# A change to a kernel

A Trainium2 kernel in raw Bass. Each change is traced through the code before it is run; then its result is given, and at the end why.

## The inputs

From the reference program:

~~~python
D_MODEL = 1024
BATCH = 1
SEQ = 128
DEPTH = 2
DEC_BATCH = 1
DEC_SEQ = 256
PAST_LEN = 128
GRID_W = 64
EPS = 1e-6
CONV_CH = 512
CONV_WIDTH = 31
N_Q_HEADS = 8
N_KV_HEADS = 2
Q_PER_KV = N_Q_HEADS // N_KV_HEADS
HEAD_DIM = 128
Q_BLOCK = 128
ROPE_THETA = 10000.0
ATTN_WIDTH = N_Q_HEADS * HEAD_DIM
KV_WIDTH = N_KV_HEADS * HEAD_DIM
IN0_WIDTH = 2 * CONV_CH + ATTN_WIDTH + 2 * KV_WIDTH
OUT0_WIDTH = CONV_CH + ATTN_WIDTH
SPLIT0 = [CONV_CH, 2 * CONV_CH, 2 * CONV_CH + ATTN_WIDTH, 2 * CONV_CH + ATTN_WIDTH + KV_WIDTH]
RET_HEADS = 8
RET_DK = 128
RET_DV = 256
RET_CHUNK = 128
RET_QK_WIDTH = RET_HEADS * RET_DK
RET_V_WIDTH = RET_HEADS * RET_DV
IN1_WIDTH = 2 * RET_QK_WIDTH + 3 * RET_V_WIDTH
SPLIT1 = [RET_QK_WIDTH, 2 * RET_QK_WIDTH, 2 * RET_QK_WIDTH + RET_V_WIDTH, 2 * RET_QK_WIDTH + 2 * RET_V_WIDTH]
N_GROUPS = 4
EXPERTS_PER_GROUP = 4
N_EXPERTS = N_GROUPS * EXPERTS_PER_GROUP
EXPERT_FF = 512
TOP_K = 2
~~~

The reference program's inputs, by name, type and shape:

~~~text
x_prompt: float32 [1, 128, 1024]
x_sample: float32 [1, 256, 1024]
cache_k0: float32 [1, 2, 128, 128]
cache_v0: float32 [1, 2, 128, 128]
state_ret_fwd1: float32 [1, 8, 128, 256]
state_ret_bwd1: float32 [1, 8, 128, 256]
c: float32 [1, 1024]
c_ctx: float32 [1024]
norm_mix_g0: float32 [1024]
mod_w0: float32 [1024, 6144]
mod_b0: float32 [6144]
in_w0: float32 [1024, 2560]
conv_w0: float32 [31, 512]
conv_b0: float32 [512]
conv_norm_g0: float32 [512]
conv_norm_b0: float32 [512]
q_norm_g0: float32 [128]
k_norm_g0: float32 [128]
out_w0: float32 [1536, 1024]
norm_ffn_g0: float32 [1024]
moe_grp_w0: float32 [1024, 4]
moe_grp_b0: float32 [4]
moe_rtr_w0: float32 [4, 1024, 4]
moe_rtr_b0: float32 [4, 4]
moe_w_gate0: float32 [16, 1024, 512]
moe_w_up0: float32 [16, 1024, 512]
moe_w_down0: float32 [16, 512, 1024]
norm_mix_g1: float32 [1024]
mod_w1: float32 [1024, 6144]
mod_b1: float32 [6144]
in_w1: float32 [1024, 8192]
ret_decay_fwd1: float32 [8]
ret_decay_bwd1: float32 [8]
out_w1: float32 [2048, 1024]
norm_ffn_g1: float32 [1024]
moe_grp_w1: float32 [1024, 4]
moe_grp_b1: float32 [4]
moe_rtr_w1: float32 [4, 1024, 4]
moe_rtr_b1: float32 [4, 4]
moe_w_gate1: float32 [16, 1024, 512]
moe_w_up1: float32 [16, 1024, 512]
moe_w_down1: float32 [16, 512, 1024]
final_norm_g: float32 [1024]
~~~

## The kernel

This version passes the check below. Parts that the changes do not touch are left out, as marked.

~~~python
from contextlib import ExitStack
import numpy as np
import concourse.bass as bass
from concourse import mybir
F32 = mybir.dt.float32
I32 = mybir.dt.int32
U32 = mybir.dt.uint32
ALU = mybir.AluOpType
ACT = mybir.ActivationFunctionType
AX = mybir.AxisListType.X
P = 128
D = 1024
KD = D // P
TT = 3
NT = TT * P
SLOT = 4096
NRING = 6
NSLOT = 8
LOW = 9064
CONV = 512
CB = CONV // P
TAPS = 31
PAD = TAPS // 2
MODW, MODS = 2048, 4
# ... lines 25 to 29 left out
QH, KH, HD = 8, 2, 128
HQK = QH + KH
# ... lines 32 to 38 left out
OVS = (NT - CAP) // OVC
OVG = 5
MORE = 10
DIRECT = PAIRS - 2
UROWS = 2 * OVC
# ... lines 44 to 58 stand in the diff
V_RW, V_RB, V_DEC, V_QKG = 280, 600, 640, 656
V_ALL = 912
STEP_CHUNK = {"q": 0, "k": 2, "v": 4, "f": 8, "b": 12}
def plan_retention():
# ... lines 63 to 68 left out
    e += [("A", 0, 0)] + f[0:2] + [("B", 0, 0)] + f[2:4] + [("A", 1, 0)] + f[4:6] + [("C", 0, 0)] + f[6:7]
    e += [("B", 1, 0)] + f[7:9]
    f = jobs("v2", "f2", "b2")
    e += [("A", 2, 0)] + [("C", 1, 0)] + outs(0, 0, 6) + [("B", 2, 0)] + f[0:2] + [("A", 3, 0)] + f[2:4]
# ... lines 73 to 80 left out
RET = plan_retention()
# ... lines 82 to 85 left out
def plan_taps():
    left, order, prior = {}, [], None
# ... lines 88 to 97 left out
STREAM, PLACE = [], []
# ... lines 99 to 112 left out
def plan_stream():
# ... lines 114 to 117 left out
    use = [("mod", 0, c) for c in range(MODS)] + [("in", 0, 0), ("in", 0, 1)]
# ... lines 119 to 121 left out
    first = sorted(set(use), key=use.index)
# ... lines 123 to 134 left out
    for n, (kind, layer, c) in enumerate(seen):
# ... lines 136 to 138 left out
INDEX = {key: i for i, key in enumerate(STREAM)}
USES = [sum(PLACE[j] == PLACE[i] for j in range(i)) for i in range(len(STREAM))]
BEFORE = [max([j for j in range(i) if PLACE[j] == PLACE[i]], default=None) for i in range(len(STREAM))]
JOBS = {}
for _c, _k in ((0, CB), (1, CB), (2, TT), (3, TT), (4, TT)):
    for _t in range(_k):
        JOBS[(0, _c, _t)] = len(JOBS) + 1
for _kind, _s, _t in RET:
    if _kind == "job":
# ... lines 148 to 156 stand in the diff
BACK_BANK = ((2, 3, 4, 7, 5, 6), (2, 3, 4, 7, 0, 1))
FEW_BACK = ((1, 2), (2, 6), (0, 4))
STEPS = ((5, 4, 1), (9, 4, 5))
NORM_BANKS = {1: (6, 0, 2), 3: (6, 4, 2)}
BACK_TO_H = {1: (4, 6, 0), 3: (0, 4, 6)}
def turn_bank(s, t, half):
    if s in NORM_BANKS:
        return NORM_BANKS[s][t] + half
    if s == 0:
        return FIRST_BANKS[half][t]
# ... lines 167 to 172 left out
PAIR_NO = {st: n for n, st in enumerate(STEPS1)}
# ... lines 174 to 182 left out
UNTIL = {e: n for n, e in enumerate(SHARED)}
# ... lines 184 to 189 left out
def backbone_kernel(nc, x_in, cst, par, fgain, cache_k, cache_v, st_in, mod_w, in_w, out_w, w_gate,
                    w_up, w_down, y_out, new_k, new_v, st_out):
    with ExitStack() as ctx:
        def sb(name, shape, dt=F32):
            return ctx.enter_context(nc.sbuf_tensor(name, shape, dt))[:]
        def sem(name):
            return ctx.enter_context(nc.semaphore(name))
        PS = ctx.enter_context(nc.psum_tensor("PS", [P, 8, 512], F32))
        ring = sb("ring", [P, NRING * SLOT])
        x = sb("x", [P, TT, D])
        hT = sb("hT", [P, KD, NT])
        gate_row = sb("gate_row", [P, 2, D])
        C = sb("C", [P, C_ALL])
        V = sb("V", [P, V_ALL])
        cond = sb("cond", [P, KD, 32])
        modc = sb("modc", [P, 2, 48, 2])
        gain = sb("gain", [P, 4, KD, 2])
# ... lines 207 to 216 left out
        def slot(i):
            if i < NRING:
                return ring[:, i * SLOT:(i + 1) * SLOT]
            o = LOW + (i - NRING) * SLOT
            return area[:, o:o + SLOT]
# ... lines 222 to 261 left out
        modrow, qk = a0(2, 512), a0(TT, HQK, HD)
# ... lines 263 to 296 left out
        par_loaded, x_loaded, cache_loaded = sem("par_loaded"), [sem(f"x_loaded{t}") for t in range(TT)], sem("cache_loaded")
        ring_loaded = [sem(f"ring_loaded{i}") for i in range(NSLOT + 1)]
        cond_ready, mod_mm, mod_copied, mod_col_mm, mod_ready, gain_ready = map(sem, (
            "cond_ready", "mod_mm", "mod_copied", "mod_col_mm", "mod_ready", "gain_ready"))
        sumsq, rms, xn_ready, xnT_mm, hT_dve, hT_act, x_ready = map(sem, (
            "sumsq", "rms", "xn_ready", "xnT_mm", "hT_dve", "hT_act", "x_ready"))
        diag_ready, gate_mm, gate_copied, proj_mm, out_slot, out_mm, out_add = map(sem, (
            "diag_ready", "gate_mm", "gate_copied", "proj_mm", "out_slot", "out_mm", "out_add"))
        sig_done, glu_done, qk_copied, qk_sq, qk_rms, qk_ready, qkT_mm, qkT_copied = map(sem, (
            "sig_done", "glu_done", "qk_copied", "qk_sq", "qk_rms", "qk_ready", "qkT_mm", "qkT_copied"))
        s_mm, s_max, exp_done, pr_ready, prT_mm, prT_copied, o_mm, o_copied, kv_out = map(sem, (
            "s_mm", "s_max", "exp_done", "pr_ready", "prT_mm", "prT_copied", "o_mm", "o_copied", "kv_out"))
        pad_zero, conv_pool, conv_dve, ln_mm, ln_var, ln_std, z_ready, zT_mm, aT_ready = map(sem, (
            "pad_zero", "conv_pool", "conv_dve", "ln_mm", "ln_var", "ln_std", "z_ready", "zT_mm", "aT_ready"))
        router_part, router_copied = sem("router_part"), sem("router_copied")
        router_mm, route_d, route_e, mem_ready, rank_mm, counts_ready, hback_mm, h_copied = map(sem, (
            "router_mm", "route_d", "route_e", "mem_ready", "rank_mm", "counts_ready", "hback_mm", "h_copied"))
        sel_ready, idx_mm, idx_ready, h_stored, gath_mm, gath_copied, egate_mm, eup_mm, silu_done, hid_ready = map(sem, (
            "sel_ready", "idx_mm", "idx_ready", "h_stored", "gath_mm", "gath_copied", "egate_mm", "eup_mm", "silu_done",
            "hid_ready"))
        hidT_mm, hidT_copied, down_mm, y_copied, pair_stored, rows_ready, y1_scaled = map(sem, (
# ... lines 318 to 323 stand in the diff
        prod_copied = sem("prod_copied")
        yd_filled, combined, selw_ready, selT_mm, selT_copied, y_gated, scat_mm, x_added = map(sem, (
            "yd_filled", "combined", "selw_ready", "selT_mm", "selT_copied", "y_gated", "scat_mm", "x_added"))
        g_loaded = [sem("g_loaded0"), sem("g_loaded1")]
        y1_back, y2_back = ([sem(f"y{i}_back{t}") for t in range(TT)] for i in (1, 2))
        expert_free = [sem("gate_free"), sem("up_free"), sem("down_free")]
        gate_half, up_half, down_half = map(sem, ("gate_half", "up_half", "down_half"))
        ov_pe, ov_act, ov_dve, ov_key, ov_stored = map(sem, ("ov_pe", "ov_act", "ov_dve", "ov_key", "ov_stored"))
        ov_picks = sem("ov_picks")
        dec_ready, mask_exp, mask_ready, job_copied, rope_done, turn_mm, turn_copied = map(sem, (
            "dec_ready", "mask_exp", "mask_ready", "job_copied", "rope_done", "turn_mm", "turn_copied"))
        kd_ready, rA_mm, smask_ready, st1_ready, rB_mm, yr_ready, yr_sq, yr_rms, mix_ready = map(sem, (
            "kd_ready", "rA_mm", "smask_ready", "st1_ready", "rB_mm", "yr_ready", "yr_sq", "yr_rms", "mix_ready"))
        mixT_mm, mixT_copied, stout_ready, state_out = map(sem, ("mixT_mm", "mixT_copied", "stout_ready", "state_out"))
        st_loaded = [sem("st_loaded0"), sem("st_loaded1")]
        y_ready, y_stored, fg_loaded = sem("y_ready"), sem("y_stored"), sem("fg_loaded")
        dve_chain, pool_chain = sem("dve_chain"), sem("pool_chain")
        def target(step):
            part = int(step[1])
# ... lines 343 to 345 left out
        def need(eng, s, value):
            if not isinstance(value, int) or value > 0:
                eng.wait_ge(s, value)
# ... lines 349 to 352 left out
        def arrived(eng, i):
            eng.wait_ge(ring_loaded[PLACE[i]], (32 if PLACE[i] == APART else 16) * (USES[i] + 1))
        def wslot(i):
            kind, _, c = STREAM[i]
            wide = kind == "out" or (kind == "moe" and c % 6 >= 4)
            return slot(PLACE[i]).rearrange("p (k n) -> p k n", n=MODW if kind == "mod" else D if wide else 512)
        def released(eng, i):
            kind, l, c = STREAM[i]
            if kind == "mod":
                eng.wait_ge(mod_mm, 12 * l + c + 1)
            elif kind == "in":
                eng.wait_ge(proj_mm, JOBS[(l, c, CB - 1 if l == 0 and c < 2 else TT - 1)])
# ... lines 365 to 373 left out
        def _(sp):
            def fill(i, src):
                sp.dma_start(slot(PLACE[i]), src).then_inc(ring_loaded[PLACE[i]], 16)
# ... lines 377 to 381 left out
            def kept(l, k):
                if l == 0 and k == 5:
                    sp.wait_ge(out_slot, 2)
                elif l == 0 and k > 5:
                    sp.wait_ge(o_mm, 2 * TT)
                    sp.wait_ge(kv_out, 64)
                    sp.wait_ge(conv_pool, 1)
                elif l == 1 and k == SUMS:
                    sp.wait_ge(proj_mm, LAST_JOB)
                    sp.wait_ge(sums_done, 6 * len(STEPS1) - 4)
                elif l == 1 and k == 4:
                    sp.wait_ge(mix_ready, 6)
                    sp.wait_ge(rB_mm, TT * 6)
                elif l == 1 and k == 6:
                    sp.wait_ge(rA_mm, 3 * RH)
                    sp.wait_ge(smask_ready, RH)
                    sp.wait_ge(kd_ready, RH)
                elif l == 1 and k > 4:
                    sp.wait_ge(rB_mm, TT * RH)
# ... lines 401 to 413 stand in the diff
                        src = mod_w[l][c]
                    elif kind == "in":
                        src = in_w[l][c if l == 0 else STEP_CHUNK[c[0]] + int(c[1])]
                    else:
                        src = out_w[l][c]
                    if PLACE[i] == TERMS and l == 1 and kind == "out":
                        sp.wait_ge(proj_mm, LAST_JOB)
                    fill(i, src)
                else:
                    if c == 0:
                        sp.wait_ge(x_ready, TT * (2 * l + 1))
                        for half, dst in enumerate((gate_row, G)):
                            sp.dma_start(dst.rearrange("p a b -> p (a b)"), expert(l, c)[:, half * 2 * D:(half + 1) * 2 * D]
                                         ).then_inc(ring_loaded[APART], 16)
                        continue
                    if c <= NSLOT:
                        kept(l, PLACE[i])
                    free(i)
                    fill(i, expert(l, c))
            sp.wait_ge(expert_free[2], 4 * PAIRS - 2)
            sp.dma_start(fg, fgain).then_inc(fg_loaded, 16)
            for t in range(TT):
                sp.wait_ge(y_ready, t + 1)
                sp.dma_start(y_out[t * P:(t + 1) * P, :], h[:, t, :]).then_inc(y_stored, 16)
# ... lines 438 to 445 stand in the diff
                                   C[:, C_SEL8:C_SEL8 + 8], start=True, stop=True)
                mm.then_inc(mod_col_mm, 1)
            def modulation(l, chunks):
                for c in chunks:
                    g, part = 3 * l + c // MODS, c % MODS
# ... lines 451 to 457 stand in the diff
                                           wslot(i)[:, kk, j * 512:j * 512 + 512], start=part == 0 and kk == 0,
                                           stop=part == MODS - 1 and kk == 1)
# ... lines 460 to 466 stand in the diff
                    turn_tile(s, t)
                if s:
                    pe.wait_ge(hT_dve, TT * s + 2)
                    pe.wait_ge(hT_act, TT * s + 2)
                    back_to_h(s, 0)
                    pe.wait_ge(hT_dve, TT * s + 4)
                    pe.wait_ge(hT_act, TT * s + 4)
            def turn_tile(s, t):
                pe.wait_ge(xn_ready, TT * s + t + 1)
                for half in range(2):
                    if t == 2 and s == 2:
                        pe.wait_ge(hT_dve, TT * s + 2)
# ... lines 479 to 481 left out
                    mm.then_inc(xnT_mm, 1)
            def back_to_h(s, t):
                for half in range(2):
                    for i in range(4):
                        mm = pe.transpose(PS[:, BACK_TO_H[s][t] + half, i * P:(i + 1) * P], hT[:, 4 * half + i, cols(t)], ident)
                    mm.then_inc(hback_mm, 1)
            def gate_rows(s, banks, chunks=range(2)):
                for c in chunks:
                    pe.wait_ge(diag_ready, 2 * s + c + 1)
                    for half in range(2):
# ... lines 492 to 513 stand in the diff
                if n < 3:
                    pe.wait_ge(glu_done if n else sig_done, n + 1)
                else:
                    pe.wait_ge(qk_copied, n - 2)
                project(lambda k: hT[:, k, cols(n % TT)], lambda k: wslot(i)[:, k, :], PS[:, n % 3, :]).then_inc(proj_mm, 1)
                if n == 0:
                    pe.wait_ge(sig_done, CB)
                for _, l, c in MODS_BEHIND[n]:
                    modulation(l, [c])
# ... lines 523 to 543 left out
            pe.wait_ge(glu_done, CB)
            pe.wait_ge(gate_copied, 4)
            pe.wait_ge(qkT_copied, 3 * TT)
            for u in range(TT * QH + 3):
# ... lines 548 to 563 left out
                if u >= 3:
# ... lines 565 to 570 left out
                    for i, kt in enumerate(tiles):
                        mm = pe.matmul(PS[:, 7, (w % 4) * P:(w % 4 + 1) * P],
                                       vv[:, kt, hd // QPK, :], prT[:, w % 2, i * P:(i + 1) * P],
                                       start=i == 0, stop=i == len(tiles) - 1)
                    if w % 4 == 3:
                        mm.then_inc(o_mm, 1)
# ... lines 577 to 583 stand in the diff
                for b in range(CB):
                    mm = pe.transpose(PS[:, 6 + t % 2, b * P:(b + 1) * P], cv[:, b, TOKCOL[t]:TOKCOL[t] + P], ident)
                mm.then_inc(ln_mm, 1)
            def conv_back(t):
# ... lines 588 to 590 left out
                for b in range(CB):
                    mm = pe.transpose(PS[:, (7, 6, 7)[t], b * P:(b + 1) * P], z[:, t, b * P:(b + 1) * P], ident)
                mm.then_inc(zT_mm, 1)
            def out0(n):
                i = INDEX[("out", 0, (1, 2, 0)[n])]
                arrived(pe, i)
                for t in range(TT):
                    if n == 2:
                        pe.wait_ge(aT_ready, t + 1)
                    for half in range(2):
                        for k in range(4):
                            lhs = aT[:, k, cols(t)] if n == 2 else oT[:, 4 * n + k, cols(t)]
# ... lines 603 to 859 left out
            for ev in RET:
# ... lines 861 to 864 left out
                if kind == "job" and ev not in UNTIL:
                    w, m = wslot(INDEX[("in", 1, a)]), PAIR_NO[a]
                    first, second, third = (UNTIL[("prod", a, i)] for i in range(3))
                    if b == 1:
                        bank_free(first)
                        product(first, 0, lambda k: hT[:, k, cols(1)], lambda k: w[:, k, 0:HALF])
                        product(first, 1, lambda k: hT[:, 4 + k, cols(1)], lambda k: w[:, 4 + k, 0:HALF]).then_inc(prod_mm, 1)
# ... lines 872 to 877 left out
                        product(first, 0, lambda k: hsum[:, 2, k, :], lambda k: term[:, 2, k, :]).then_inc(proj_mm, 1)
                    else:
                        pe.wait_ge(term_ready, 4 * m + 4)
                        product(second, 1, lambda k: hT[:, 4 + k, cols(2)], lambda k: term[:, 3, k, :]).then_inc(prod_mm, 1)
# ... lines 882 to 884 left out
                        mm.then_inc(proj_mm, 1)
                elif kind == "job":
                    i = INDEX[("in", 1, a)]
                    arrived(pe, i)
                    if a == "q0":
# ... lines 890 to 893 left out
                        pe.wait_ge(hT_dve, 2 * TT + 2 + b)
                        pe.wait_ge(hT_act, 2 * TT + 2 + b)
                    project(lambda k: hT[:, k, cols(b)], lambda k: wslot(i)[:, k, :], PS[:, n % 3, :]).then_inc(proj_mm, 1)
# ... lines 897 to 953 left out
                elif kind == "C":
# ... lines 955 to 959 left out
                            mm = pe.transpose(PS[:, 6 + t // 2, (t % 2 * 2 + i) * P:(t % 2 * 2 + i + 1) * P],
                                              mix[:, t, i * P:(i + 1) * P], ident)
                        if t:
                            mm.then_inc(mixT_mm, 1)
# ... lines 964 to 975 stand in the diff
            def norm_stats(s, t):
                if s and t == 0:
                    preload(ACT.Sqrt)
                if s == 0:
                    act.wait_ge(x_loaded[t], 16)
# ... lines 981 to 984 left out
                act.activation(stat[:, 4 + t:5 + t], stat[:, t:t + 1], ACT.Sqrt, bias=eps, scale=1.0 / D).then_inc(rms, 1)
            def last_stats(s):
# ... lines 987 to 990 left out
                act.activation(stat[:, 13:14], stat[:, 12:13], ACT.Identity, bias=eps, scale=1.0 / D).then_inc(half_sq, 1)
                act.wait_ge(x_ready, TT * s)
                act.activation(xn[:, 2, 512:D], x[:, 2, 512:D], ACT.Square, accum_out=stat[:, 2:3]).then_inc(sumsq, 1)
                act.wait_ge(half_sq, 2 * l + 2)
                act.wait_ge(sumsq, TT * s + 3)
                act.activation(stat[:, 6:7], stat[:, 2:3], ACT.Sqrt, bias=stat[:, 13:14], scale=1.0 / D).then_inc(rms, 1)
# ... lines 997 to 1003 stand in the diff
                                       bias=modc[:, l, shift + k, cnd(t):cnd(t) + 1], scale=gain[:, s, k, cnd(t):cnd(t) + 1])
                a.then_inc(hT_act, 1)
            def norm(s):
                for t in range(2):
                    norm_stats(s, t)
                if s == 2:
                    norm_evac(s, 0)
                if s % 2:
                    last_stats(s)
                else:
# ... lines 1014 to 1025 stand in the diff
                                   ACT.Identity, bias=modc[:, 0, k, 1:2], scale=gain[:, 0, k, 1:2]).then_inc(hT_act, 1)
            def gate_copies(s, banks, rows=range(4)):
                for i in rows:
                    act.wait_ge(gate_mm, 4 * s + i + 1)
                    act.activation(gate_row[:, i // 2, (i % 2) * 512:(i % 2) * 512 + 512],
                                   PS[:, banks[i % len(banks)], :], ACT.Copy).then_inc(gate_copied, 1)
            act.sem_inc(ov_stored, 16)
            act.wait_ge(par_loaded, 32)
# ... lines 1034 to 1048 stand in the diff
            for n in range(3 * TT):
                c, t = n // TT, n % TT
                heads = range(4 * c, 4 * c + 4) if c < 2 else range(QH, HQK)
                r = 16 + 4 * (n % 2)
                if n == 3 * TT - 1:
                    gate_copies(0, (3, 4), range(2))
                act.wait_ge(proj_mm, JOBS[(0, 2 + c, t)])
# ... lines 1056 to 1059 left out
                if c == 2:
                    act.activation(vv[:, (0, 2, 3)[t], :, :].rearrange("p a b -> p (a b)"), PS[:, n % 3, KH * HD:512], ACT.Copy)
                act.wait_ge(qk_sq, n + 1)
                act.activation(stat[:, r:r + len(heads)], stat[:, r + 8:r + 8 + len(heads)], ACT.Sqrt, bias=eps,
                               scale=1.0 / HD).then_inc(qk_rms, 1)
                act.wait_ge(qk_inv, n + 1)
                for i, hd in enumerate(heads):
                    a = act.activation(qk[:, t, hd, :], PS[:, n % 3, i * HD:(i + 1) * HD], ACT.Copy,
                                       scale=stat[:, r + i:r + i + 1])
# ... lines 1069 to 1091 left out
            for u in range(TT * QH + 3):
                if u < TT * QH:
# ... lines 1094 to 1096 left out
                    act.activation(pr[:, u % 3, 0:n], PS[:, 3 + u % 2, 0:n], ACT.Exp, bias=stat[:, 46 + u % 2:47 + u % 2],
                                   scale=HD ** -0.5, accum_out=stat[:, 48 + u % 2:49 + u % 2]).then_inc(exp_done, 1)
                    if u % 3 == 0:
                        mod_copies(1, [MODS + u // 3])
                if 2 <= u < TT * QH + 2:
# ... lines 1102 to 1104 left out
                    act.activation(prT[:, w % 2, 0:n], PS[:, 5 + w % 2, 0:n], ACT.Copy).then_inc(prT_copied, 1)
                if u >= 3 and (u - 3) % 4 == 3:
                    g = (u - 3) // 4
                    act.wait_ge(o_mm, g + 1)
                    act.activation(oT[:, 4 * (g % 2):4 * (g % 2) + 4, cols(g // 2)],
                                   PS[:, 7, :].rearrange("p (a b) -> p a b", a=4),
                                   ACT.Copy).then_inc(o_copied, 1)
            for t in range(TT):
                act.wait_ge(ln_var, t + 1)
                act.activation(stat[:, 58 + t % 2:59 + t % 2], stat[:, 57:58], ACT.Sqrt, bias=eps).then_inc(ln_std, 1)
            act.wait_ge(rest_loaded, 32)
            for t in range(TT):
                act.wait_ge(zT_mm, t + 1)
                for b in range(CB):
                    a = act.activation(aT[:, b, cols(t)], PS[:, (7, 6, 7)[t], b * P:(b + 1) * P], ACT.Silu,
                                       bias=V[:, V_CNB + b:V_CNB + b + 1], scale=V[:, V_CNG + b:V_CNG + b + 1])
                a.then_inc(aT_ready, 1)
            def experts(l):
# ... lines 1123 to 1125 left out
                act.activation(parts.rearrange("p a b -> p (a b)"), PS[:, 3, 0:NT], ACT.Copy).then_inc(router_copied, 1)
                for i in range(6):
                    act.wait_ge(hback_mm, 6 * l + i + 1)
                    act.activation(h[:, i // 2, (i % 2) * 512:(i % 2) * 512 + 512], PS[:, BACK_TO_H[s][i // 2] + i % 2, :],
                                   ACT.Copy).then_inc(h_copied, 1)
# ... lines 1131 to 1139 left out
                def gathered(p, half):
                    act.wait_ge(gath_mm, 2 * (base + p) + half + 1)
                    act.activation(gT[:, 4 * half:4 * half + 4, :].rearrange("p a b -> p (a b)"), PS[:, 2 + half, :],
                                   ACT.Copy).then_inc(gath_copied, 1)
                def store(src, at, landed):
                    act.dma_start(yd[bass.ds(at, P), :], src).then_inc(landed, 16)
                def unit(p, a, b, at, stored, n, bound):
                    act.wait_ge(ov_pe, a + 1)
                    act.activation(gT_few.rearrange("p a b -> p (a b)"), PS[:, 2, :], ACT.Copy).then_inc(ov_act, 1)
# ... lines 1149 to 1158 left out
                    act.activation(hidT[:, 0:2, :].rearrange("p a b -> p (a b)"), PS[:, 4, 0:HALF], ACT.Copy).then_inc(ov_act, 1)
                    if p < DIRECT:
                        act.wait_ge(ov_pe, a + 5)
                        act.wait_ge(ov_stored, stored)
                        act.activation(y_ov[:, 0:512], PS[:, 5, :], ACT.Copy).then_inc(ov_act, 1)
# ... lines 1164 to 1170 left out
                def scale_back(t):
                    act.wait_ge(y1_back[t], 16 * (l + 1))
                    act.activation(y1[l][t], y1[l][t], ACT.Identity, scale=there[:, 0, t:t + 1]).then_inc(y1_scaled, 1)
                def pair(p):
# ... lines 1175 to 1197 left out
                    if direct:
                        act.wait_ge(selT_mm, d + 1)
                        act.activation(selT.rearrange("p a b -> p (a b)"), PS[:, 7, 0:NT], ACT.Copy).then_inc(selT_copied, 1)
                    act.wait_ge(hidT_mm, g + 1)
                    act.activation(hidT.rearrange("p a b -> p (a b)"), PS[:, 4, :], ACT.Copy).then_inc(hidT_copied, 1)
# ... lines 1203 to 1211 left out
                    else:
                        need(act, pair_stored, 16 * (DIRECT * l + p))
                        for half in range(2):
                            act.wait_ge(down_mm, 2 * g + half + 1)
                            act.activation(ysb[:, half * 512:half * 512 + 512], PS[:, 5 + half, :],
                                           ACT.Copy).then_inc(y_copied, 1)
# ... lines 1218 to 1261 left out
            def copy_products(a):
                n, part = PAIR_NO[a], int(a[1])
# ... lines 1264 to 1273 left out
                act.activation(products, PS[:, UNTIL[("prod", a, 0)] % 3, :], ACT.Copy).then_inc(prod_copied, 1)
                act.wait_ge(proj_mm, JOBS[(1, a, 1)])
                act.activation(target(a)[:, 1024 + HALF:1536], PS[:, UNTIL[("prod", a, 0)] % 3, 0:HALF],
                               ACT.Copy).then_inc(prod_copied, 1)
            load_state(0)
            load_state(1)
            act.activation(dec[:, 4, :], V[:, V_DEC:V_DEC + 16], ACT.Exp).then_inc(dec_ready, 1)
            act.wait_ge(dec_ready, 2)
            lgam = dec[:, 4, :]
            for d in range(2):
                for h0, pc in ((0, (0, 1)[d]), (1, (2, 3)[d])):
                    act.activation(dec[:, h0, d * RH:(d + 1) * RH], lgam[:, d * RH:(d + 1) * RH], ACT.Exp,
                                   scale=C[:, C_POS + pc:C_POS + pc + 1])
            act.activation(dec[:, 2, :], lgam, ACT.Exp, scale=float(P)).then_inc(dec_ready, 1)
# ... lines 1288 to 1293 left out
            for ev in RET:
# ... lines 1295 to 1301 left out
                elif kind == "job" and ev in COPY_NO:
                    act.wait_ge(proj_mm, JOBS[(1, a, b)])
                    bank, part = UNTIL[ev] % 3, int(a[1])
# ... lines 1305 to 1318 left out
                    act.activation(dst[:, b, :], PS[:, bank, :],
                                   ACT.Silu if a[0] in "fb" else ACT.Copy).then_inc(job_copied, 1)
                elif kind == "gate":
                    gate_copies(2, [3, 4, 5, 6])
                elif kind == "turn":
                    for t in range(TT):
                        for j, dst in enumerate((q1T, k1T)):
                            act.wait_ge(turn_mm, 6 * a + 2 * t + j + 1)
                            act.activation(dst[:, :, cols(t)], PS[:, 3 + j, :].rearrange("p (a b) -> p a b", a=4),
                                           ACT.Copy, scale=DK ** -0.5 if j else 1.0).then_inc(turn_copied, 1)
                elif kind == "A":
                    act.wait_ge(rA_mm, 3 * a + 2)
                    need(act, state_out, 32 * a)
                    act.activation(stout.rearrange("p a b -> p (a b)"), PS[:, 4, :], ACT.Copy).then_inc(stout_ready, 1)
# ... lines 1333 to 1335 left out
                elif kind == "B":
# ... lines 1337 to 1346 left out
                    act.activation(stat[:, 24:30], stat[:, 16:22], ACT.Sqrt, bias=eps, scale=1.0 / DV).then_inc(yr_rms, 1)
                elif kind == "C":
# ... lines 1349 to 1357 left out
                    act.activation(mixT[:, o:o + 2, cols(2)], PS[:, 7, 0:2 * P].rearrange("p (a b) -> p a b", a=2),
                                   ACT.Copy).then_inc(mixT_copied, 1)
# ... lines 1360 to 1368 left out
        def _(pool):
            pool.memset(cond, 0.0).then_inc(cond_ready, 1)
            pool.memset(apad, 0.0).then_inc(pad_zero, 1)
            pool.wait_ge(rest_loaded, 32)
            pool.wait_ge(glu_done, CB)
# ... lines 1374 to 1405 left out
            for i in range(MORE):
                pool.dma_start(yd[(DIRECT + i) * P:(DIRECT + i + 1) * P, :], C[:, 0:D]).then_inc(yd_filled, 16)
# ... lines 1408 to 1414 left out
            for a in range(RH):
# ... lines 1416 to 1419 left out
                for i, (t, d) in enumerate(((0, 0), (0, 1), (1, 0), (2, 1))):
# ... lines 1421 to 1426 left out
        def _(dve):
            links = [0]
            def mark(ins):
                links[0] += 1
                ins.then_inc(dve_chain, 1)
# ... lines 1432 to 1446 stand in the diff
                                                 V[:, V_NG + 8 * s:V_NG + 8 * s + 8].unsqueeze(2).to_broadcast([P, KD, 2]),
# ... lines 1448 to 1454 stand in the diff
                if s == 4 and t == 0:
                    dve.wait_ge(fg_loaded, 16)
                if s < 4:
                    dve.tensor_scalar(xn[:, t, :], x[:, t, :], stat[:, 8 + t:9 + t], None, ALU.mult).then_inc(xn_ready, 1)
# ... lines 1459 to 1461 left out
            def norm(s, ahead=0):
                l, shift = s // 2, 24 * (s % 2)
                def evac(t):
                    dve.wait_ge(xnT_mm, 2 * (TT * s + t) + 1)
                    for k in range(4):
                        i = dve.tensor_scalar(hT[:, k, cols(t)], PS[:, turn_bank(s, t, 0), k * P:(k + 1) * P],
                                              gain[:, s, k, cnd(t):cnd(t) + 1], modc[:, l, shift + k, cnd(t):cnd(t) + 1],
                                              ALU.mult, ALU.add)
                    i.then_inc(hT_dve, 1)
                for t in range(ahead, 2):
                    scaled(s, t)
                evac(0)
                scaled(s, 2)
# ... lines 1475 to 1490 stand in the diff
                    dve.tensor_tensor(diags[s][:, c, :, :], ident.unsqueeze(1).to_broadcast([P, KD, P]),
                                      modc[:, l, piece:piece + KD, c].unsqueeze(2).to_broadcast([P, KD, P]),
                                      ALU.mult).then_inc(diag_ready, 1)
            def rope(a, b, src, heads, cos, sin):
                sin = sin.rearrange("p (x y j) -> p x y j", x=2, y=2)
                dve.tensor_tensor(a, src, cos.unsqueeze(1).to_broadcast([P, heads, P]), ALU.mult)
                for x in range(2):
                    s4 = src[:, :, 64 * x:64 * x + 64].rearrange("p h (y j) -> p h y j", y=2)
                    b4 = b[:, :, 64 * x:64 * x + 64].rearrange("p h (y j) -> p h y j", y=2)
                    for y in range(2):
                        i = dve.tensor_tensor(b4[:, :, y, :], s4[:, :, 1 - y, :],
                                              sin[:, x, y, :].unsqueeze(1).to_broadcast([P, heads, 32]), ALU.mult)
# ... lines 1503 to 1538 left out
            for b in range(CB):
                dve.wait_ge(sig_done, b + 1)
                dve.wait_ge(proj_mm, JOBS[(0, 0, b)])
# ... lines 1542 to 1596 left out
            for i in range(6):
# ... lines 1598 to 1601 left out
                part = tm[:, o:o + 512]
# ... lines 1603 to 1612 left out
            def experts(l):
# ... lines 1614 to 1643 left out
                dve.tensor_tensor(mem.rearrange("p t (g e) -> p t g e", g=NG), oh.unsqueeze(3).to_broadcast(t44),
                                  o1.unsqueeze(2).to_broadcast(t44), ALU.mult).then_inc(mem_ready, 1)
# ... lines 1646 to 1855 left out
            dve.wait_ge(hT_dve, 2 * TT + 4)
            dve.wait_ge(hT_act, 2 * TT + 4)
# ... lines 1858 to 1869 left out
            def roped(ev):
# ... lines 1871 to 1873 left out
                rope(rtmp[:, 0, :].rearrange("p (a b) -> p a b", a=4), rtmp[:, 1, :].rearrange("p (a b) -> p a b", a=4),
                     src, 4, C[:, C_COS + P * (b - 1):C_COS + P * b],
                     C[:, C_SIN + P * (b - 1):C_SIN + P * b]).then_inc(rope_done, 1)
            def pair_sums(a, b):
                m = PAIR_NO[a]
                if b == 0:
# ... lines 1880 to 1882 left out
                    if m:
                        dve.wait_ge(proj_mm, JOBS[(1, STEPS1[m - 1], 2)])
# ... lines 1885 to 1905 left out
                dve.wait_ge(proj_mm, JOBS[(1, a, 2)])
# ... lines 1907 to 1913 left out
            order = list(RET)
# ... lines 1915 to 1995 left out
def shape_constants():
# ... lines 1997 to 2004 left out
    c[:, C_MF:C_MF + P] = i[None, :] >= i[:, None]
    c[:, C_MB:C_MB + P] = i[:, None] >= i[None, :]
# ... lines 2007 to 2011 left out
    for t in range(2):
        for a in range(2):
            for y in range(2):
                o = P * t + 64 * a + 32 * y
                c[:, C_COS + o:C_COS + o + 32] = cos[a, t * P:(t + 1) * P]
                c[:, C_SIN + o:C_SIN + o + 32] = sin[a, t * P:(t + 1) * P] * (-1 if y == 0 else 1)
# ... lines 2018 to 2023 stand in the diff
    c[:, C_POS + 2] = P - 1 - i
    c[:, C_POS + 3] = i
    c[:, C_EPS] = EPS
    for t in range(TT):
        c[:, C_TOK + t] = t * P + i
    c[:, C_E64:C_E64 + NE] = np.arange(NE) * CAP - 1
    c[:, C_DESC:C_DESC + 4] = np.arange(4, 0, -1)
    c[:, C_EARLIER:C_EARLIER + 16] = np.tril(np.ones((4, 4)), -1).reshape(-1)
    c[:, C_STEP:C_STEP + OVS] = CAP + np.arange(OVS) * OVC
    c[:, C_LAND:C_LAND + 2 * OVS] = OVC
    c[:, C_LAND] = CAP
    c[:, C_TRI:C_TRI + PAIRS * PAIRS] = np.tril(np.ones((PAIRS, PAIRS)), -1).reshape(-1)
    return c
def kernel(**inputs):
# ... lines 2038 to 2042 left out
    def chunks(v):
        return v.reshape(-1, P).T
    rows = [chunks(a["mod_b0"]), chunks(a["mod_b1"])]
# ... lines 2046 to 2057 left out
    def given(name, v):
        arrays[name] = _np.ascontiguousarray(v)
        return nc.dram_tensor(name, v.shape, _mybir.dt.from_np(v.dtype), kind="ExternalInput").ap()
    def made(name, shape):
        return nc.dram_tensor(name, shape, _mybir.dt.from_np(_np.dtype("float32")), kind="ExternalOutput").ap()
    xs = _np.concatenate([a["x_prompt"][0], a["x_sample"][0]])
    args = [given("x_in", xs), given("cst", shape_constants()), given("par", _np.concatenate(rows, axis=1)),
            given("fgain", _np.broadcast_to(a["final_norm_g"], (P, D))),
            given("cache_k", a["cache_k0"][0]), given("cache_v", a["cache_v0"][0]),
            [given("st_f", a["state_ret_fwd1"][0]), given("st_b", a["state_ret_bwd1"][0])]]
    def slots(w, rows, columns):
        r, n = w.shape[0] // rows, w.shape[1] // columns
        w = w.reshape(r, rows // P, P, n, columns).transpose(3, 0, 2, 1, 4)
        return w.reshape(n * r, P, rows // P * columns)
# ... lines 2072 to 2078 stand in the diff
    args += [made("y_out", (NT, D)), made("new_k", (KH, P, HD)), made("new_v", (KH, P, HD)),
             [made("new_st_f", (RH, DK, DV)), made("new_st_b", (RH, DK, DV))]]
    backbone_kernel(nc, *args)
    r = _run(nc, [arrays], core_ids=[0]).results[0]
    y = r["y_out"]
    return (y[None, 0:P], y[None, P:NT], r["new_k"][None], r["new_v"][None], r["new_st_f"][None], r["new_st_b"][None])
~~~

## The check

Each version is built for the chip and then run in the instruction-level simulator with its race detector on. The run must end, and the outputs must be finite and agree with the reference within bounds. A version can fail by a data race, a semaphore race, a deadlock, NaN or inf, wrong values, a read of memory that it has not written, or a refusal by the build. The simulator fills memory that was never written with NaN and refuses most reads of bytes that still belong to an earlier tile. The race detector takes semaphore waits and drains, with what follows from them, as order. Queue order serves between TensorE's matmuls and transposes, except in the row-tile case below; on another engine it does not order a compute instruction's write after an earlier compute instruction's read, whatever the distance. It also counts as data races, when nothing orders them, two engines on one PSUM bank and 32-partition quadrant, reads included; two matmuls from different row tiles of one tiling mode into one bank and quadrant; and two Pool instructions in which different Q7 cores both read or both write the same 16 partitions, the cores being counted from each operand's start partition. A wait on an engine's compute instruction covers its earlier compute instructions. Most reads of SBUF or PSUM bytes last written under another tensor's name are refused, padding included.

## Change 1, to the kernel above

~~~diff
--- before.py
+++ after.py
@@ -44,15 +44,15 @@
 YROWS = (DIRECT + MORE) * P
 EPS = 1e-6
 BIG = 1e30
-C_ID, C_SEL8, C_EPS = 0, 128, 136
-C_EARLY = 138
-C_ONE, C_IOTA, C_UPPER = 138, 266, 330
-C_DF, C_DB, C_MF, C_MB = 458, 586, 714, 842
-C_COS, C_SIN = 970, 1226
-C_POS, C_SEL20 = 1482, 1486
-C_TOK, C_E64, C_STEP, C_LAND, C_TRI = 1506, 1509, 1525, 1535, 1555
-C_DESC, C_EARLIER = 1619, 1623
-C_ALL = 1639
+C_ID, C_SEL8, C_EPS, C_SEL4 = 0, 128, 136, 138
+C_EARLY = 142
+C_ONE, C_IOTA, C_UPPER = 142, 270, 334
+C_DF, C_DB, C_MF, C_MB = 462, 590, 718, 846
+C_COS, C_SIN = 974, 1230
+C_POS, C_SEL20 = 1486, 1490
+C_TOK, C_E64, C_STEP, C_LAND, C_TRI = 1510, 1513, 1529, 1539, 1559
+C_DESC, C_EARLIER = 1623, 1627
+C_ALL = 1643
 V_MODB, V_NG, V_COND = 0, 96, 128
 V_EARLY = 144
 V_CB, V_CNG, V_CNB, V_CW = 144, 148, 152, 156
@@ -148,9 +148,10 @@
         JOBS[(1, _s, _t)] = len(JOBS) + 1
 JOBS0 = 2 * CB + 3 * TT
 MOD_COLS = (5, 0)
+FIRST_MOD, FIRST_COLS = 6, 0
 def mod_bank(g):
     return 6 + g % 2 if g < 4 else 1 + g % 2
-FIRST_BANKS = ((4, 0, 1), (7, 2, 3))
+FIRST_BANKS = ((1, 2, 3), (7, 4, 5))
 GLU_BANK = ((6, 1, 2, 3), (0, 4, 5, 7))
 SECOND_BANKS = ((5, 6), (3, 4), (7, 5))
 BACK = ((0, 0), (1, 0), (0, 1), (2, 0), (1, 1), (2, 1))
@@ -318,6 +319,7 @@
             "hidT_mm", "hidT_copied", "down_mm", "y_copied", "pair_stored", "rows_ready", "y1_scaled"))
         early_ready = sem("early_ready")
         rest_loaded = sem("rest_loaded")
+        in_half = sem("in_half")
         half_ready, half_sq = sem("half_ready"), sem("half_sq")
         qk_inv = sem("qk_inv")
         hsum_ready, term_ready, prod_mm, sums_done = map(sem, ("hsum_ready", "term_ready", "prod_mm", "sums_done"))
@@ -401,13 +403,16 @@
                     sp.wait_ge(yr_sq, RH)
             sp.dma_start(V[:, 0:V_EARLY], par[:, 0:V_EARLY]).then_inc(par_loaded, 16)
             sp.dma_start(C[:, 0:C_EARLY], cst[:, 0:C_EARLY]).then_inc(par_loaded, 16)
+            for t in range(TT):
+                sp.dma_start(x[:, t, :], x_in[t * P:(t + 1) * P, :]).then_inc(x_loaded[t], 16)
             for i, (kind, l, c) in enumerate(STREAM):
-                if i == MODS + 1:
+                if i == 2:
+                    sp.dma_start(slot(PLACE[MODS])[:, 0:SLOT // 2], in_w[0][0][:, 0:SLOT // 2]).then_inc(in_half, 16)
+                if i == MODS:
+                    sp.dma_start(slot(PLACE[i])[:, SLOT // 2:], in_w[0][0][:, SLOT // 2:]).then_inc(ring_loaded[PLACE[i]], 16)
                     sp.dma_start(V[:, V_EARLY:], par[:, V_EARLY:]).then_inc(rest_loaded, 16)
                     sp.dma_start(C[:, C_EARLY:], cst[:, C_EARLY:]).then_inc(rest_loaded, 16)
-                if i == 2:
-                    for t in range(TT):
-                        sp.dma_start(x[:, t, :], x_in[t * P:(t + 1) * P, :]).then_inc(x_loaded[t], 16)
+                    continue
                 if kind != "moe":
                     free(i)
                     if kind == "mod":
@@ -438,8 +443,27 @@
             sp.wait_ge(y_stored, 16 * TT)
         @block.tensor
         def _(pe):
+            def first_modulation(h, part):
+                i = INDEX[("mod", 0, 2 * h + part)]
+                arrived(pe, i)
+                if h and part == 0:
+                    pe.wait_ge(mod_copied, 1)
+                w = slot(PLACE[i]).rearrange("p (k b n) -> p k b n", k=4, b=2)
+                for kk in range(4):
+                    for b in range(2):
+                        j = 2 * b + kk % 2
+                        mm = pe.matmul(PS[32 * j:32 * j + 32, FIRST_MOD, :], cond[:, 4 * part + kk, :], w[:, kk, b, :],
+                                       start=part == 0 and kk < 2, stop=part == 1 and kk >= 2)
+                mm.then_inc(mod_mm, 1)
+            def first_columns(h):
+                pe.wait_ge(mod_copied, h + 1)
+                for i in range(4):
+                    o = 16 * h + 4 * i
+                    mm = pe.matmul(PS[:, FIRST_COLS, o:o + 4], modrow[:, 1 - h, i * P:(i + 1) * P],
+                                   C[:, C_SEL4:C_SEL4 + 4], start=True, stop=True)
+                mm.then_inc(mod_col_mm, 1)
             def columns(l, g):
-                pe.wait_ge(mod_copied, g + 1)
+                pe.wait_ge(mod_copied, g + 2)
                 for i in range(4):
                     o = ((g % 3) * 4 + i) * 8
                     mm = pe.matmul(PS[:, MOD_COLS[l], o:o + 8], modrow[:, g % 2, i * P:(i + 1) * P],
@@ -451,7 +475,7 @@
                     i = INDEX[("mod", l, c)]
                     arrived(pe, i)
                     if part == 0:
-                        need(pe, mod_copied, g - 1)
+                        need(pe, mod_copied, g if g > 1 else 0)
                     for kk in range(2):
                         for j in range(4):
                             mm = pe.matmul(PS[32 * j:32 * j + 32, mod_bank(g), :], cond[:, 2 * part + kk, :],
@@ -460,7 +484,7 @@
                     mm.then_inc(mod_mm, 1)
                     if part == 0 and c and (l, c) != (0, MODS):
                         columns(l, g - 1)
-                if (l, chunks[-1]) in ((1, 11), (0, MODS - 1)):
+                if (l, chunks[-1]) == (1, 11):
                     columns(l, g)
             def norm_turn(s):
                 for t in range(TT):
@@ -492,22 +516,37 @@
                         pe.matmul(PS[:, banks[2 * c + half], :], ones,
                                   diags[s][:, c, 4 * half:4 * half + 4, :].rearrange("p a b -> p (a b)"),
                                   start=True, stop=True).then_inc(gate_mm, 1)
-            def project(lhs, rhs, out, order=range(KD), first=False):
-                for n, k in enumerate(order):
-                    if first:
-                        pe.wait_ge(hT_dve if k < 4 else hT_act, k % 4 + 1)
-                    mm = pe.matmul(out, lhs(k), rhs(k), start=n == 0, stop=n == KD - 1)
+            def project(lhs, rhs, out, ks=range(KD)):
+                for k in ks:
+                    mm = pe.matmul(out, lhs(k), rhs(k), start=k == 0, stop=k == KD - 1)
                 return mm
+            def glu_part(c, b, ks=range(KD)):
+                i = INDEX[("in", 0, c)]
+                return project(lambda k: wslot(i)[:, k, b * P:(b + 1) * P], lambda k: hT[:, k, :], PS[:, GLU_BANK[c][b], 0:NT], ks)
             pe.wait_ge(cond_ready, 2)
-            modulation(0, range(2))
+            first_modulation(0, 0)
             norm_turn(0)
-            modulation(0, range(2, MODS))
-            for c in range(2):
-                i = INDEX[("in", 0, c)]
-                arrived(pe, i)
-                for b in range(CB):
-                    project(lambda k: wslot(i)[:, k, b * P:(b + 1) * P], lambda k: hT[:, k, :], PS[:, GLU_BANK[c][b], 0:NT],
-                            (0, 4, 1, 5, 2, 6, 3, 7), c == 0 and b == 0).then_inc(proj_mm, 1)
+            first_modulation(0, 1)
+            first_columns(0)
+            pe.wait_ge(in_half, 16)
+            pe.wait_ge(hT_dve, 2)
+            pe.wait_ge(hT_act, 2)
+            for b in (1, 2):
+                glu_part(0, b, range(4))
+            first_modulation(1, 0)
+            first_modulation(1, 1)
+            glu_part(0, 3, range(2))
+            first_columns(1)
+            glu_part(0, 3, range(2, 4))
+            glu_part(0, 0, range(4))
+            arrived(pe, INDEX[("in", 0, 0)])
+            pe.wait_ge(hT_dve, 4)
+            pe.wait_ge(hT_act, 4)
+            for b in range(CB):
+                glu_part(0, b, range(4, KD)).then_inc(proj_mm, 1)
+            arrived(pe, INDEX[("in", 0, 1)])
+            for b in range(CB):
+                glu_part(1, b).then_inc(proj_mm, 1)
             for n in range(3 * TT):
                 i = INDEX[("in", 0, 2 + n // TT)]
                 arrived(pe, i)
@@ -577,7 +616,7 @@
             pe.wait_ge(conv_dve, 1)
             pe.wait_ge(conv_pool, 1)
             pe.wait_ge(o_copied, 2 * TT)
-            pe.wait_ge(mod_ready, 4)
+            pe.wait_ge(mod_ready, 5)
             def conv_tokens(t):
                 if t == 2:
                     pe.wait_ge(z_ready, 1)
@@ -964,12 +1003,15 @@
             experts(1)
         @block.scalar
         def _(act):
+            def first_copy(h):
+                act.wait_ge(mod_mm, 2 * h + 2)
+                act.activation(modrow[:, 1 - h, :], PS[:, FIRST_MOD, :], ACT.Copy).then_inc(mod_copied, 1)
             def mod_copies(l, chunks):
                 for c in chunks:
                     if c % MODS == MODS - 1:
                         g = 3 * l + c // MODS
                         act.wait_ge(mod_mm, 12 * l + c + 1)
-                        need(act, mod_col_mm, g - 1)
+                        act.wait_ge(mod_col_mm, g)
                         act.activation(modrow[:, g % 2, :], PS[:, mod_bank(g), :], ACT.Copy).then_inc(mod_copied, 1)
             def preload(func):
                 act.activation(stat[:, 62:63], eps, func)
@@ -997,7 +1039,7 @@
             def norm_evac(s, t):
                 l, shift = s // 2, 24 * (s % 2)
                 act.wait_ge(xnT_mm, 2 * (TT * s + t) + 2)
-                act.wait_ge(gain_ready, (1, 2, 3, 3)[s])
+                act.wait_ge(gain_ready, (2, 3, 4, 4)[s])
                 for i in range(4):
                     k = 4 + i
                     a = act.activation(hT[:, k, cols(t)], PS[:, turn_bank(s, t, 1), i * P:(i + 1) * P], ACT.Identity,
@@ -1014,12 +1056,12 @@
                     norm_stats(s, 2)
                 for t in range(s == 2, TT):
                     norm_evac(s, t)
-            def first_evac():
-                b = FIRST_BANKS[1]
+            def first_evac(h):
+                b = FIRST_BANKS[h]
                 act.wait_ge(xnT_mm, 2 * TT)
-                act.wait_ge(gain_ready, 1)
-                for i in range(4):
-                    k, c = 4 + i, slice(i * P, (i + 1) * P)
+                act.wait_ge(gain_ready, h + 1)
+                for i in (2, 3):
+                    k, c = 4 * h + i, slice(i * P, (i + 1) * P)
                     act.activation(hT[:, k, 0:P], PS[:, b[0], c], ACT.Identity, bias=modc[:, 0, k, 0:1],
                                    scale=gain[:, 0, k, 0:1])
                     act.activation(hT[:, k, P:NT].rearrange("p (a b) -> p a b", a=2), PS[:, b[1]:b[2] + 1, c],
@@ -1034,15 +1076,14 @@
             act.wait_ge(cond_ready, 1)
             act.activation(cond[:, :, 0:2], V[:, V_COND:V_COND + 16].rearrange("p (k c) -> p k c", c=2),
                            ACT.Silu).then_inc(cond_ready, 1)
-            mod_copies(0, range(1))
             for i in range(KH):
                 act.dma_start(kc[:, i, :], cache_k[i]).then_inc(cache_loaded, 16)
                 act.dma_start(vv[:, 1, i, :], cache_v[i]).then_inc(cache_loaded, 16)
-            mod_copies(0, range(1, 2))
             for t in range(TT):
                 norm_stats(0, t)
-            mod_copies(0, range(2, 4))
-            first_evac()
+            for part in range(2):
+                first_copy(part)
+                first_evac(part)
             for b in range(CB):
                 act.wait_ge(proj_mm, JOBS[(0, 1, b)])
                 act.activation(sig[:, b, :], PS[:, GLU_BANK[1][b], 0:NT], ACT.Sigmoid).then_inc(sig_done, 1)
@@ -1432,15 +1473,28 @@
                 return links[0]
             def link(ins):
                 dve.wait_ge(dve_chain, mark(ins))
+            def first_columns(h):
+                def blocks(v, names):
+                    return v.rearrange(f"p (b h i) {names} -> p h b i {names}", b=2, h=2)[:, h]
+                dve.wait_ge(mod_col_mm, h + 1)
+                dve.tensor_tensor(blocks(modc[:, 0, 0:16, :], "c"),
+                                  PS[:, FIRST_COLS, 16 * h:16 * h + 16].rearrange("p (i b c) -> p b i c", i=4, b=2),
+                                  blocks(V[:, V_MODB:V_MODB + 16], "").unsqueeze(3).to_broadcast([P, 2, 4, 2]),
+                                  ALU.add).then_inc(mod_ready, 1)
+                dve.wait_ge(mod_ready, h + 1)
+                dve.scalar_tensor_tensor(gain[:, 0, 4 * h:4 * h + 4, :], modc[:, 0, KD + 4 * h:KD + 4 * h + 4, :], 1.0,
+                                         V[:, V_NG + 4 * h:V_NG + 4 * h + 4].unsqueeze(2).to_broadcast([P, 4, 2]),
+                                         ALU.add, ALU.mult).then_inc(gain_ready, 1)
+                dve.wait_ge(gain_ready, h + 1)
             def mod_columns(l, n, a, b, sites):
-                dve.wait_ge(mod_col_mm, (1, 2, 3, 6)[n])
+                dve.wait_ge(mod_col_mm, (2, 3, 4, 7)[n])
                 for g in range(a // 2, b // 2):
                     i = dve.tensor_tensor(modc[:, l, 16 * g:16 * g + 16, :].rearrange("p (j i) c -> p j i c", j=4),
                                           PS[:, MOD_COLS[l], 32 * g:32 * g + 32].rearrange("p (i j c) -> p j i c", i=4, j=4),
                                           V[:, V_MODB + 48 * l + 16 * g:V_MODB + 48 * l + 16 * g + 16].rearrange(
                                               "p (j i) -> p j i", j=4).unsqueeze(3).to_broadcast([P, 4, 4, 2]), ALU.add)
                 i.then_inc(mod_ready, 1)
-                dve.wait_ge(mod_ready, n + 1)
+                dve.wait_ge(mod_ready, n + 2)
                 for s in sites:
                     scale = KD * (1 + 3 * (s % 2))
                     j = dve.scalar_tensor_tensor(gain[:, s, :, :], modc[:, l, scale:scale + KD, :], 1.0,
@@ -1448,7 +1502,7 @@
                                                  ALU.add, ALU.mult)
                 if sites:
                     j.then_inc(gain_ready, 1)
-                    dve.wait_ge(gain_ready, n + (n == 0))
+                    dve.wait_ge(gain_ready, n + 1)
             def scaled(s, t):
                 dve.wait_ge(rms, TT * s + t + 1)
                 link(dve.reciprocal(stat[:, 8 + t:9 + t], stat[:, 4 + t:5 + t]))
@@ -1475,16 +1529,17 @@
                 evac(1)
                 evac(2)
             def first_norm():
-                b = FIRST_BANKS[0]
                 for t in range(TT):
                     scaled(0, t)
-                mod_columns(0, 0, 0, 2, [0])
-                dve.wait_ge(xnT_mm, 2 * TT - 1)
-                for k in range(4):
-                    c = slice(k * P, (k + 1) * P)
-                    dve.tensor_scalar(hT[:, k, 0:P], PS[:, b[0], c], gain[:, 0, k, 0:1], modc[:, 0, k, 0:1], ALU.mult, ALU.add)
-                    dve.tensor_scalar(hT[:, k, P:NT].rearrange("p (a b) -> p a b", a=2), PS[:, b[1]:b[2] + 1, c],
-                                      gain[:, 0, k, 1:2], modc[:, 0, k, 1:2], ALU.mult, ALU.add).then_inc(hT_dve, 1)
+                for part in range(2):
+                    b = FIRST_BANKS[part]
+                    first_columns(part)
+                    dve.wait_ge(xnT_mm, 2 * TT)
+                    for i in range(2):
+                        k, c = 4 * part + i, slice(i * P, (i + 1) * P)
+                        dve.tensor_scalar(hT[:, k, 0:P], PS[:, b[0], c], gain[:, 0, k, 0:1], modc[:, 0, k, 0:1], ALU.mult, ALU.add)
+                        dve.tensor_scalar(hT[:, k, P:NT].rearrange("p (a b) -> p a b", a=2), PS[:, b[1]:b[2] + 1, c],
+                                          gain[:, 0, k, 1:2], modc[:, 0, k, 1:2], ALU.mult, ALU.add).then_inc(hT_dve, 1)
             def gate_diag(s, chunks=range(2)):
                 l, piece = s // 2, 16 + 24 * (s % 2)
                 for c in chunks:
@@ -2018,6 +2073,8 @@
     for j in range(4):
         c[32 * j, C_SEL8 + 2 * j] = 1
         c[32 * j + 1, C_SEL8 + 2 * j + 1] = 1
+        c[32 * j, C_SEL4 + j // 2 * 2] = 1
+        c[32 * j + 1, C_SEL4 + j // 2 * 2 + 1] = 1
         c[32 * j:32 * j + 20, C_SEL20:C_SEL20 + 20] = np.eye(20)
     c[:, C_POS] = i + 1
     c[:, C_POS + 1] = P - i
@@ -2072,7 +2129,13 @@
     def pair_halves(w, k, columns):
         w = w.reshape(PAIRS, 2, 2, k, P, columns).transpose(0, 2, 4, 1, 3, 5)
         return w.reshape(2 * PAIRS, P, 2 * k * columns)
-    for n, rows, columns in (("mod_w", 256, 2048), ("in_w", D, 512), ("out_w", 512, D)):
+    def first_modulation(w):
+        w = w[:, 0:2 * D].reshape(2, 4, P, 2, 2, 512).transpose(4, 0, 2, 1, 3, 5)
+        return w.reshape(MODS, P, 4 * D)
+    mods = [slots(a[f"mod_w{l}"], 256, 2048) for l in range(2)]
+    mods[0] = _np.concatenate([first_modulation(a["mod_w0"]), mods[0][MODS:]])
+    args.append([given(f"mod_w{l}", mods[l]) for l in range(2)])
+    for n, rows, columns in (("in_w", D, 512), ("out_w", 512, D)):
         args.append([given(f"{n}{l}", slots(a[f"{n}{l}"], rows, columns)) for l in range(2)])
     for n, rows, columns in (("moe_w_gate", D, FF), ("moe_w_up", D, FF), ("moe_w_down", FF, D)):
         args.append([given(f"{n}{l}", pair_halves(a[f"{n}{l}"], rows // (2 * P), columns)) for l in range(2)])
~~~

### Trace

1. The hunks in order.
   - Constants: `C_SEL4` takes columns 138..141 and later offsets move by 4, so `C_ALL` becomes 1643.
   - `FIRST_MOD` is bank 6, `FIRST_COLS` is bank 0, and `FIRST_BANKS` becomes ((1,2,3),(7,4,5)).
   - New semaphore `in_half`.
   - SP queue: `x` is loaded ahead of the stream; the first `in` chunk comes in two halves, one on `in_half` and one on its ring semaphore.
   - PE: `first_modulation`, `first_columns`; `mod_copied` thresholds move by one; `project` takes `ks`; `glu_part` splits the GLU products.
   - `mod_ready` threshold 4 becomes 5.
   - ACT: `first_copy(h)`, a new `mod_col_mm` wait, `gain_ready` thresholds, and `first_evac(h)` over blocks 2 and 3.
   - DVE: `first_columns(h)`, shifted thresholds, and `first_norm` over blocks 0 and 1 of each half.
   - Host: `C_SEL4` rows and a new layout for the first four `mod_w0` chunks.

2. First modulation arithmetic. The host array has shape (h, part, P, kk, b, 512). For h=0, part=0, `w[:, kk, b, :]` holds rows 128*kk and columns 1024*b + 512*h, which matches `cond[:, 4 * part + kk, :]`. Quadrant j = 2b + kk%2: for b=0, kk=0 and 2 go to quadrant 0, kk=1 and 3 to quadrant 1. `start=part == 0 and kk < 2` is the first write of each quadrant, and `stop` falls on its last. Does one start clear another group's bits? The Trainium skill's PSUM page makes the clear per bank and written quadrant, and each output is exactly one quadrant. It closes. `C_SEL4 + j // 2 * 2` adds quadrants 0,1 into columns 0,1 and quadrants 2,3 into columns 2,3, as the split sum needs.

3. Columns back to `modc`. `o = 16 * h + 4 * i` stores (i, b, c), and DVE reads `"p (i b c) -> p b i c"`. The destination `"p (b h i) c"` with [:, h] is piece 8b + 4h + i. The column 1024b + 512h + 128i is that same piece. The gain of half h uses pieces `KD + 4 * h` onwards, just written and waited for with `mod_ready, h + 1`. Values agree.

4. `modrow` reuse. h=0 uses row 1, h=1 row 0. Then g=1 uses row 1 and waits `mod_col_mm` at least 1, which is the first reader done. g=2 uses row 0 and waits 2; g=3 uses row 1 and waits 3, after columns of g=1. `columns` waits `g + 2`: two first copies plus g=1 is 3. All agree.

5. Shifted thresholds. `mod_col_mm` (2,3,4,7): two first columns, then g=1 gives 3 and g=2 gives 4. `mod_ready` is 2 after the first part, so n=1 ends at 3, n + 2. `gain_ready` is 2 after the first part; n=2 gives 3 and n=3 gives 4, if n=1 has no sites (its call is left out). `(2, 3, 4, 4)[s]` agrees with that.

6. SP stream. At i=2 the first half goes to `slot(PLACE[MODS])`; `STREAM[MODS]` is ("in", 0, 0) according to the printed start of `use`. At i=4 the second half gives 16 on the ring semaphore, and `continue` avoids a second fill. PE waits `in_half` before k=0..3 and `arrived` before k=4..7; with 512 columns per k, SLOT//2 is exactly four k. This closes.

7. Can this prologue deadlock? PE runs mod(0,0), the turns, mod(0,1), then waits `mod_copied` 1, which ACT posts after `mod_mm` 2. `first_columns(0)` posts `mod_col_mm` 1; DVE posts `gain_ready` 1; DVE and ACT each post two `hT` increments; PE passes its waits for 2. Then mod(1,0) and mod(1,1) give `mod_mm` 4, ACT makes copy 2, and `first_columns(1)` follows. No cycle.

8. PE reuse of banks. `first_columns(1)` writes bank 0 after DVE read its first half: PE already waited `hT_dve` 2, later than that read on DVE. Banks 1 to 3 are taken by `glu_part(0, ...)` after both `hT` waits for 2. Bank 6 is taken by `glu_part(0, 0, range(4))` after `mod_copied` 2. Banks 0, 4, 5 and 7 are taken after both waits for 4. PE against its readers is ordered.

9. What of the two readers against each other? In the old code DVE read `FIRST_BANKS[0]` = 4, 0, 1 and ACT read `FIRST_BANKS[1]` = 7, 2, 3, so the engines never shared a bank. Now ACT has `b = FIRST_BANKS[h]` and `for i in (2, 3)`, reading `PS[:, b[0], c]`. DVE has `b = FIRST_BANKS[part]` and `for i in range(2)`, reading the same `PS[:, b[0], c]` with other columns. For part 0:
   - DVE reads bank 1 columns 0..255, and banks 2 and 3 in the same columns;
   - ACT reads bank 1 columns 256..511, and banks 2 and 3 in those columns.
   All 128 partitions are covered, so every quadrant is shared.

10. Is there an order between them? ACT's waits before its reads: `xnT_mm, 2 * TT` and `gain_ready, h + 1`. DVE posts `gain_ready` 1 before its own reads, then waits `gain_ready` and `xnT_mm, 2 * TT` and reads at once. ACT therefore starts after DVE's gain instruction but not after DVE's `hT` instructions. DVE waits on nothing that ACT posts after its evacuation: `mod_col_mm` 2 is only for part 1. In the first evacuation neither engine waits for the other's `hT_act` or `hT_dve`; PE alone waits for both there. So the part 0 reads of bank 1 are unordered both ways, likewise banks 2 and 3.

11. Do disjoint columns or reads save it? The PSUM page says that ScalarE reading with VectorE reading one bank and quadrant raises a collision even on disjoint columns, and the check counts reads. They do not. Part 1 repeats it on banks 7, 4 and 5.

12. Could anything fail before that? The build side: `blocks` gives three free dims at most, [2, 4, 2], with one PSUM input on DVE; matmul outputs start at partitions 0, 32, 64, 96 and stay within a bank. `cond` is written for all 32 columns by the memset and SiLU before `cond_ready` 2. Nothing there refuses.

13. Weighing: the arithmetic, thresholds and PE bank reuse hold. The ACT and DVE reads of banks 1, 2 and 3 in the first evacuation have no order on any schedule, and they come early, before any output. The forecast is a data race through a PSUM bank conflict.

Verdict before the run: it fails with a data race (chance of passing: 4 in 100).

### Result

The version failed with a data race.

~~~text
PsumBankConflict: PSUM bank conflict (core 0): DVE READ(PS) and the earlier Activation READ(PS) both use PSUM bank 1, partitions 0-31, and nothing orders them: the earlier instruction is Activation instruction #15 and engine DVE is only synchronized with Activation instructions through #12.
Prior Instruction I-7333 : ACT Activation out=[dt.float32@hT_set+1152:[[3072, 128], [1, 128]]] in=[dt.float32@PS_set+896:[[4096, 128], [1, 128]], dt.float32@modc_set+6:[[192, 128], [1, 1]], dt.float32@gain_set+6:[[64, 128], [1, 1]], 0] func=ActivationFunctionType.Identity 
Current Instruction I-11128 : DVE TensorScalarPtr wait:S[xnT_mm]>=6 out=[dt.float32@hT_set:[[3072, 128], [1, 128]]] in=[dt.float32@PS_set+512:[[4096, 128], [1, 128]], dt.float32@gain_set:[[64, 128], [1, 1]], dt.float32@modc_set:[[192, 128], [1, 1]]] op0=AluOpType.mult reverse0=False op1=AluOpType.add reverse1=False apply_transpose=False is_tensor_scalar_addr=False is_scalar_tensor_tensor=False is_tensor_tensor_scan=False negate_second_output=False 
~~~

## Trying a fix

Step 9 found it, with steps 10 and 11. `PS_set+896` is ACT's block 3 of bank 1, written to `hT_set+1152`; `PS_set+512` is DVE's block 0 of that bank. DVE knows Activation through #12, and the read is #15. A repair must separate the engines by bank.

~~~diff
--- before.py
+++ after.py
@@ -1061,10 +1061,10 @@
                 act.wait_ge(xnT_mm, 2 * TT)
                 act.wait_ge(gain_ready, h + 1)
-                for i in (2, 3):
+                for i in range(4):
                     k, c = 4 * h + i, slice(i * P, (i + 1) * P)
-                    act.activation(hT[:, k, 0:P], PS[:, b[0], c], ACT.Identity, bias=modc[:, 0, k, 0:1],
-                                   scale=gain[:, 0, k, 0:1])
-                    act.activation(hT[:, k, P:NT].rearrange("p (a b) -> p a b", a=2), PS[:, b[1]:b[2] + 1, c],
-                                   ACT.Identity, bias=modc[:, 0, k, 1:2], scale=gain[:, 0, k, 1:2]).then_inc(hT_act, 1)
+                    a = act.activation(hT[:, k, P:NT].rearrange("p (a b) -> p a b", a=2), PS[:, b[1]:b[2] + 1, c],
+                                       ACT.Identity, bias=modc[:, 0, k, 1:2], scale=gain[:, 0, k, 1:2])
+                    if i % 2:
+                        a.then_inc(hT_act, 1)
             def gate_copies(s, banks, rows=range(4)):
                 for i in rows:
@@ -1536,9 +1536,10 @@
                     first_columns(part)
                     dve.wait_ge(xnT_mm, 2 * TT)
-                    for i in range(2):
+                    for i in range(4):
                         k, c = 4 * part + i, slice(i * P, (i + 1) * P)
-                        dve.tensor_scalar(hT[:, k, 0:P], PS[:, b[0], c], gain[:, 0, k, 0:1], modc[:, 0, k, 0:1], ALU.mult, ALU.add)
-                        dve.tensor_scalar(hT[:, k, P:NT].rearrange("p (a b) -> p a b", a=2), PS[:, b[1]:b[2] + 1, c],
-                                          gain[:, 0, k, 1:2], modc[:, 0, k, 1:2], ALU.mult, ALU.add).then_inc(hT_dve, 1)
+                        a = dve.tensor_scalar(hT[:, k, 0:P], PS[:, b[0], c], gain[:, 0, k, 0:1], modc[:, 0, k, 0:1],
+                                              ALU.mult, ALU.add)
+                        if i % 2:
+                            a.then_inc(hT_dve, 1)
             def gate_diag(s, chunks=range(2)):
                 l, piece = s // 2, 16 + 24 * (s % 2)
~~~

DVE now reads banks 1 and 7; ACT reads 2, 3 and 4, 5, so no bank is shared in or across the two parts. Every block and tile of `hT` is still written once. Each engine still posts two increments per half, the second after its last write, so the waits for 2 and 4 and all later counts hold. The remaining risk is a second fault hidden in a left-out line or in the shifted thresholds. Chance of passing: 84 in 100.

The patched version passed the check.

The run confirms that with DVE on bank `b[0]` and ACT on `b[1]` and `b[2]` no conflict is left in the simulator; the patched version was not run on a chip. The patch cures the fault and keeps both engines unordered and each half's early start. It gives up the even split: ACT takes two tiles of each block, DVE one. "A repair must separate the engines by bank" is too strong: a wait between the readers would also do.

## Why change 1 failed

The rule comes from the check and from the Trainium skill's PSUM page: two engines on one bank and quadrant need an order, two reads of disjoint columns included. Before the change, separate banks protected these lines: DVE read 4, 0, 1 and ACT 7, 2, 3. Reads that overlap in time would collide on a chip too, and colliding readers mostly get wrong data.

The trace in hindsight. The forecast was right, and steps 9 to 11 decided it. Step 5 rested on a left-out call for n=1, and marked it so. The failing run settles only the conflict on bank 1; those on banks 2 and 3, and on 7, 4 and 5, were not reached by it, but follow from the same lines and are absent from the patched version. The patched version keeps the thresholds, columns and stream of steps 2 to 8, and the simulator found no fault there.

To carry over. When an evacuation is re-split between ScalarE and VectorE, list the PSUM banks each reads between common waits: disjoint columns of one bank and quadrant still collide, reads included, so split by bank or quadrant, or order them.
